# A change to a kernel

A Trainium2 kernel in raw Bass. Each change is traced through the code before it is run; then its result is given, and at the end why.

## The inputs

From the reference program:

~~~python
D_MODEL = 1024
BATCH = 1
SEQ = 256
DEPTH = 2
D_NSA = 512
D_LRU = 512
D_CONV = 512
D_MIX = D_NSA + D_LRU + D_CONV
HEAD_DIM = 64
N_HEADS = D_NSA // HEAD_DIM
N_KV = 2
N_REP = N_HEADS // N_KV
KV_W = N_KV * HEAD_DIM
L_CMP = 32
S_CMP = 16
CMP_HIDDEN = 256
L_SLC = 64
K_SEL = 16
WINDOW = 512
Q_BLOCK = 128
N_BRANCH = 3
ROPE_THETA = 10000.0
LRU_BLOCKS = 8
LRU_BLOCK_W = D_LRU // LRU_BLOCKS
LRU_CONV = 4
LRU_C = 8.0
CONV_K = 31
EPS = 1e-6
NEG = -1e30
FORCE = 1e4
COL_SIZES = (D_NSA, KV_W, KV_W, KV_W, KV_W, KV_W, KV_W, N_HEADS * N_BRANCH,
             D_NSA, D_LRU, D_LRU, D_CONV, D_CONV, D_CONV)
N_IN = D_NSA * 2 + KV_W * 6 + N_HEADS * N_BRANCH + D_LRU * 2 + D_CONV * 3
DEPTH_2 = 1
GRID_W = 64
CTX_LEN = 256
N_MOD = 6
MLA_HEADS = 4
MLA_Q_RANK = 256
MLA_KV_RANK = 128
MLA_NOPE = 128
MLA_ROPE = 64
MLA_V = 128
MLA_QK = MLA_NOPE + MLA_ROPE
ROPE_AXIS = MLA_ROPE // 2
ROPE_BASE = 10000.0
ML_HEADS = 4
ML_QK = 64
ML_V = 128
ML_CHUNK = 64
CONV_W = 3
PEER_HEADS = 8
def setup_inputs(seed=0):
    out = dict(first_inputs(seed))
    for name, value in second_inputs(seed + 1).items():
        if name != "x":
            out[name + "_2"] = value
    return out
def setup_inputs(seed=0):
    import zlib
    import numpy as np
    out = dict(_drawn_inputs(seed))
    spreads = {}
    factors = {'norm_g': 3.872,
     'b_gate': 8.0,
     'cmp_pos': 8.0,
     'lru_b_a': 8.0,
     'lru_b_i': 8.0,
     'conv_dw_b': 3.957,
     'conv_ln_g': 6.725,
     'conv_ln_b': 7.409,
     'final_g': 2.676,
     'b_ada_2': 5.685,
     'g_norm1_2': 8.0,
     'g_cq_2': 8.0,
     'g_ckv_2': 8.0,
     'g_qn_2': 8.0,
     'g_kn_2': 8.0,
     'b_igate_2': 64.0,
     'g_mlstm_2': 64.0,
     'g_norm2_2': 29.051}
    for name, (base, spread) in spreads.items():
        noise = np.random.default_rng([zlib.crc32(name.encode()), seed]).standard_normal(out[name].shape)
        drawn = base * np.exp(spread * noise) if base else spread * noise
        out[name] = __import__('jax').numpy.asarray(drawn.astype(out[name].dtype))
    for name, factor in factors.items():
        out[name] = (out[name] * factor).astype(out[name].dtype)
    return out
~~~

## The kernel

This version passes the check below. Parts that the changes do not touch are left out, as marked.

~~~python
from contextlib import ExitStack
import numpy as np
import concourse.bass as bass
from concourse import mybir
F32 = mybir.dt.float32
I32 = mybir.dt.int32
U32 = mybir.dt.uint32
ALU = mybir.AluOpType
ACT = mybir.ActivationFunctionType
AX = mybir.AxisListType
MUL, ADD, SUB, MAX, MIN = ALU.mult, ALU.add, ALU.subtract, ALU.max, ALU.min
P = 128
T = 256
NT = T // P
D = 1024
KT = D // P
# ... lines 17 to 19 left out
HEADS, KV, HD = 8, 2, 64
REP = HEADS // KV
WIDE = 512
FT = WIDE // P
NCMP, CMP_PAD, L_CMP, S_CMP, CMP_HID = 15, 16, 32, 16, 256
# ... lines 25 to 29 left out
MLA_H, NOPE, ROPE2, MLA_V = 4, 128, 64, 128
QK = NOPE + ROPE2
Q_RANK, KV_RANK = 256, 128
ML_H, ML_QK, ML_V = 4, 64, 128
# ... lines 34 to 38 left out
TILES = 2 * NT
SIDE = 32
# ... lines 41 to 58 left out
    inv = (np.float32(10000.0) ** (-np.arange(0, HD, 2, dtype=np.float32) / np.float32(HD)))
# ... lines 60 to 68 left out
    at, where = 0, {}
# ... lines 70 to 96 left out
class Events:
# ... lines 98 to 100 left out
    def sem(self, event):
        name = SEMAPHORE.get(event, event)
        if name not in self.sems:
            self.sems[name], self.value[name] = self.nc.alloc_semaphore(name), 0
# ... lines 105 to 115 left out
    def at(self, name, *key):
        return self.sem(name), self.counted[(name, *key)] if self.counted else 1
class Runs:
    def __init__(self, events, engine, name):
        self.events, self.engine, self.name = events, engine, name
        self.newest, self.met = None, {}
    def wait_ge(self, sem, value):
        if self.met.get(sem.name, 0) < value:
            self.engine.wait_ge(sem, value)
            self.met[sem.name] = value
# ... lines 126 to 128 left out
    def mark(self, ins, tell=None):
# ... lines 130 to 132 left out
    def mm(self, out, lhsT, rhs, start=True, stop=True, tell=None, **kw):
        ins = self.engine.matmul(out, lhsT, rhs, start=start, stop=stop, **kw)
        if tell:
            self.mark(ins, tell)
    def turn(self, out, a, ident, tell=None):
# ... lines 138 to 141 left out
    def tt(self, out, a, b, op, tell=None, settled=True):
        if settled:
            self.settle()
        return self.mark(self.engine.tensor_tensor(out, a, b, op), tell)
# ... lines 146 to 151 left out
    def stt(self, out, a, s, b, op0, op1, tell=None, settled=True):
# ... lines 153 to 155 left out
    def copy(self, out, a, tell=None, settled=True):
        if settled:
            self.settle()
        return self.mark(self.engine.tensor_copy(out, a), tell)
    def inverse(self, out, a, tell=None):
        self.settle()
        return self.mark(self.engine.reciprocal(out, a), tell)
    def total(self, out, a, op, tell=None):
        self.settle()
        return self.mark(self.engine.tensor_reduce(out, a, AX.X, op), tell)
    def fill(self, out, value, tell=None):
        return self.mark(self.engine.memset(out, value), tell)
    def scan(self, out, a, b, init, op0, op1, tell=None, settled=True):
# ... lines 169 to 171 left out
    def with_total(self, out, a, b, scale, init, op0, op1, total, tell=None):
# ... lines 173 to 175 left out
    def f(self, out, a, func, tell=None, settled=True, **kw):
        if settled:
            self.settle()
        return self.mark(self.engine.activation(out, a, func, **kw), tell)
    def copy(self, out, a, tell=None):
        self.settle()
        return self.mark(self.engine.copy(out, a), tell)
class Gp(Runs):
    def tt(self, out, a, b, op, tell=None):
        self.settle()
        return self.mark(self.engine.tensor_tensor(out, a, b, op), tell)
    def copy(self, out, a, tell=None):
        self.settle()
        return self.mark(self.engine.tensor_copy(out, a), tell)
# ... lines 190 to 197 left out
    def rotate(self, *rotation):
        self.rotation, self.newest = rotation, -1
    def take(self, *key):
        self.newest = (self.newest + 1) % len(self.rotation)
        bank = self.rotation[self.newest]
        if self.turns[bank]:
            self.pe.wait_ge(self.events.sem(f"bank{bank}_emptied"), self.turns[bank])
        self.turns[bank] += 1
        self.events.table[("bank of", *key)] = bank
        self.events.table[(f"bank{bank}_emptied", *key)] = self.turns[bank]
        return self.tiles[bank]
# ... lines 209 to 212 left out
    def tile(self, *key):
        return self.tiles[self.where(key)]
    def filled(self, *key):
        return (f"bank{self.where(key)}_filled", *key)
    def emptied(self, *key):
        return (f"bank{self.where(key)}_emptied", *key)
# ... lines 219 to 222 left out
        self.at = ev.at
# ... lines 224 to 229 left out
        self.banks = Banks(ev, self.pe, tiles)
        self.held = tiles[4:]
    def full(self, *key):
        return self.at(*self.banks.filled(*key))
    def taken(self, *key):
        return self.at(*self.banks.emptied(*key))
def wide(ap, shape):
    return ap.to_broadcast(shape)
# ... lines 238 to 242 left out
    def tile(name, shape, dt=F32):
        return stack.enter_context(nc.sbuf_tensor("cond_" + name, shape, dt))[:]
# ... lines 245 to 248 left out
    def tile(name, shape, dt=F32):
        return stack.enter_context(nc.sbuf_tensor(name, shape, dt))[:]
# ... lines 251 to 279 left out
LAYER_WEIGHTS = (
# ... lines 281 to 290 left out
WEIGHT_AT = {w[0]: i for i, w in enumerate(LAYER_WEIGHTS)}
LAYER_ADA = ((0, 1, 2, 3), (6, 7, 8, 9))
def weight(m, l, name):
    _, buffers, _, k, n = LAYER_WEIGHTS[WEIGHT_AT[name]]
    buffer = buffers[l]
    view = m["weights"][buffer][:, 0:k * n].rearrange("p (k n) -> p k n", k=k)
# ... lines 297 to 317 left out
        bank = c.banks.take("xT", l, tt, half)
# ... lines 319 to 323 left out
    bank = c.banks.take("gT", l)
# ... lines 325 to 332 left out
def block_squares(c, block, x, name, tt):
    act = c.act
    total, inverse, root = block_sums(c, name, tt)
    if name == "x":
        act.wait_ge(*c.taken("out0", DEPTH - 1, tt, 1))
# ... lines 338 to 344 left out
    act.f(root, inverse, ACT.Sqrt, tell=("block_root", name, tt))
def block_normed(c, block, x, name, tt):
    dve = c.dve
    total, inverse, root = block_sums(c, name, tt)
# ... lines 349 to 360 left out
        bank = c.banks.take("blockT", name, tt, half)
# ... lines 362 to 381 left out
def mix_product(c, m, name, o, t, n):
    view, landed = mix_weight(m, name)
    bank = c.banks.take(name, o)
    c.pe.wait_ge(*c.at(*landed))
# ... lines 386 to 392 left out
def first_tensor(c, m, block, K, l):
    pe, at, take, filled = c.pe, c.at, c.banks.take, c.banks.filled
    ident, hT, mixT, cond = K["ident"], m["hT"], m["mixT"], m["cond"]
    qT, kT, vr, S, PT, O = m["qT"], m["kT"], m["vr"], m["S"], m["PT"], c.held
    def by_feature(name, ch):
        view, landed = weight(m, l, name)
        bank = take(name, l, ch)
        pe.wait_ge(*at(*landed))
# ... lines 401 to 404 left out
    def by_token(name, tt, n=WIDE, l=l):
        view, landed = weight(m, l, name)
        bank = take(name, l, tt)
        pe.wait_ge(*at(*landed))
# ... lines 409 to 419 left out
    bank = take("vec", l)
# ... lines 421 to 429 left out
        bank = take("cond_vec")
# ... lines 431 to 435 left out
        bank = take(name, l)
# ... lines 437 to 443 left out
        bank = take("qT", l, ch)
# ... lines 445 to 451 left out
    bank = take("posT", l)
# ... lines 453 to 469 left out
    def compress(b):
        view, landed = weight(m, l, f"cmp{b}")
        bank = take("cmp_rows", l, b)
        pe.wait_ge(*at("blk_ready", l))
        pe.wait_ge(*at(*landed))
# ... lines 475 to 479 left out
        bank = take("cmp", l, b)
# ... lines 481 to 485 left out
        bank = take("kcT", l)
# ... lines 487 to 493 left out
        bank = take("vc", l)
# ... lines 495 to 500 left out
        banks = [take("scores", l, u + g) for g in range(KV)]
# ... lines 502 to 507 left out
        banks = [take("c_scores", l, u, g) for g in range(KV)]
# ... lines 509 to 513 left out
        bank = take("turned", l, u)
# ... lines 515 to 521 left out
        bank = take("turned", l, u)
# ... lines 523 to 545 left out
        bank = take("yT", l, qt)
# ... lines 547 to 551 left out
        bank = take(name, l)
# ... lines 553 to 555 left out
    def pointwise(ch):
        view, landed = weight(m, l, "pw2")
        bank = take("pw", l, ch)
        pe.wait_ge(*at(*landed))
# ... lines 560 to 564 left out
    def mix_out(key, parts, tt, n):
        bank = take(key, l, tt, n)
        for i in parts:
            view, landed = weight(m, l, f"out{i}")
            pe.wait_ge(*at(*landed))
# ... lines 570 to 573 left out
    def modulation(j):
        view, landed = weight(m, l, "ada" + "ABCD"[j])
        bank = take("ada", l, j)
        pe.wait_ge(*at(*landed))
        pe.wait_ge(*at("sT_ready", 0))
        for k in range(KT):
            g = k % 4
            pe.mm(bank[SIDE * g:SIDE * g + SIDE, :], cond["sT"][:, k, :], view[:, k, :], start=k < 4, stop=k >= 4,
                  tell=filled("ada", l, j) if k == KT - 1 else None, skip_group_check=True, tile_position=(0, SIDE * g))
    def modulation_turned(j):
        bank = take("mod", l, j)
        pe.wait_ge(*c.taken("ada", l, j))
# ... lines 586 to 666 left out
def load_weights(c, m, A, l, name):
# ... lines 668 to 671 left out
    for l0, (_, b0, product, _, _) in reversed(order[:here]):
        if b0[l0] == buffer:
            sp.wait_ge(*c.full(product[0], l0, *product[1:]))
            break
    src = A[f"ada{LAYER_ADA[l]['ABCD'.index(name[3:])]}" if name.startswith("ada") else f"layer{l}_{name}"]
    view, landed = weight(m, l, name)
# ... lines 678 to 699 left out
    sp, at, one = c.sp, c.at, slice(l, l + 1)
# ... lines 701 to 716 left out
def first_sync(c, m, block, K, A, l):
    sp, at = c.sp, c.at
# ... lines 719 to 739 left out
    if l + 1 == DEPTH:
        sp.wait_ge(*c.full("ada", l, 3))
# ... lines 742 to 761 left out
def mean_inverse(dve, out, sums, width, tell):
    dve.ts(out, sums, 1.0 / width, MUL, EPS, ADD)
    dve.inverse(out, out, tell=tell)
def first_vector_start(c, m, K):
    dve, at = c.dve, c.at
    for name in ("bd", "ubuf", "lbuf", "blk"):
        dve.fill(m[name], 0.0, tell=("bd_zeroed", 0) if name == "bd" else None)
    dve.fill(m["cond"]["sT"], 0.0, tell=("sT_zeroed", 0))
def positions_vector(c, m, K):
    dve, at = c.dve, c.at
# ... lines 772 to 780 left out
    for tt in range(NT):
# ... lines 782 to 791 left out
    dve, small = c.dve, m["small"]
# ... lines 793 to 802 left out
            dve.ts(m["hT"][:, kt, tt * P:tt * P + P], c.banks.tile("xT", l, tt, half)[:, k * P:k * P + P],
                   m["gT"][:, kt:kt + 1], MUL, tell=c.banks.emptied("xT", l, tt, half) if k == 3 else None,
                   settled=False)
# ... lines 806 to 810 left out
    dve, at, emptied = c.dve, c.at, c.banks.emptied
    tile, full = c.banks.tile, c.full
    hT, vec, mixT, cond = m["hT"], m["vec"], m["mixT"], m["cond"]
    fa, fb, fc, fd, conv, xc = m["fa"], m["fb"], m["fc"], m["fd"], m["conv"], m["xc"]
    ubuf, lbuf = m["ubuf"], m["lbuf"]
    def taps(out, src, row_w, row_b, first, end, tell=None):
# ... lines 817 to 830 left out
        taps(conv, ubuf, ROW_DW, ROW_DWB, first, end, tell=("conv_done", l) if end == DW_TAPS else None)
# ... lines 832 to 834 left out
    cos, sin, r1, r2, qr, kr, vr = (m[n] for n in ("cos", "sin", "r1", "r2", "qr", "kr", "vr"))
    def rotate(tt, out, src, g, i, bank_tell=None, tell=None):
# ... lines 837 to 847 left out
        dve.tt(v2, a, s4, MUL, tell=bank_tell)
# ... lines 849 to 851 left out
    def queries(tt, l=l):
        dve.wait_ge(*full("q", l, tt))
        rotate(tt, qr[:, tt, :].rearrange("p (i g d) -> p g i d", g=KV, d=HD), one_head(tile("q", l, tt)[:, :]), KV, REP,
               emptied("q", l, tt), ("q_rotated", l, tt))
    def compressed_rotated(tt, l=l):
        dve.wait_ge(*full("kvc", l, tt))
        bank = tile("kvc", l, tt)
        if tt == 0 and l:
            dve.wait_ge(*at("values_done", l - 1, len(UNITS) - 1))
        both = bank[:, :].rearrange("p (b s g d) -> p b s g d", b=2, s=2, d=HD)
# ... lines 862 to 900 left out
        dve.ts(sT, sT, 0.5, MUL, tell=("sT_ready", 0))
# ... lines 902 to 907 left out
    for tt in range(NT):
        dve.wait_ge(*full("kvw", l, tt))
        bank = tile("kvw", l, tt)
# ... lines 911 to 930 left out
    taps(xc, lbuf, ROW_LC, ROW_LCB, 0, LRU_TAPS, tell=("xc_ready", l))
    S, mx, PT, sums, coef = m["S"], m["mx"], m["PT"], m["sums"], m["coef"]
# ... lines 933 to 943 left out
        of = slice(qt * CMP_PAD, qt * CMP_PAD + CMP_PAD)
# ... lines 945 to 951 left out
        dve.tt(pc, pc, wide(mc.unsqueeze(2), [P, HEADS, CMP_PAD]), SUB, tell=("c_shifted", l, u))
# ... lines 953 to 1012 left out
    mean, inv, root, act, zc = r1, r2, yt[:, 0:T], m["conv_act"], m["zc"]
# ... lines 1014 to 1019 left out
        dve.tt(conv, conv, wide(mean.unsqueeze(1), [P, FT, T]), SUB, tell=("conv_centred", l))
# ... lines 1021 to 1023 left out
        dve.inverse(inv, inv, tell=("conv_inverse", l))
# ... lines 1025 to 1033 left out
        dve.stt(act, act, 1.0, conv, ADD, MUL, tell=("conv_act_ready", l))
# ... lines 1035 to 1042 left out
    def modulation(j):
        a = LAYER_ADA[l][j]
        dve.wait_ge(*full("mod", l, j))
        bias = wide(cond["vec"][:, R_ADA + 4 * a:R_ADA + 4 * a + 4].unsqueeze(2), [P, 4, 2])
        dve.tt(cond["mod"][:, 4 * a:4 * a + 4, :], tile("mod", l, j)[:, 0:8].rearrange("p (n a) -> p n a", a=2), bias, ADD,
               tell=emptied("mod", l, j))
# ... lines 1049 to 1124 left out
def first_scalar(c, m, block, x, l):
    act, at, emptied = c.act, c.at, c.banks.emptied
    tile, full = c.banks.tile, c.full
# ... lines 1128 to 1131 left out
    def squares(l, tt):
        if l:
            act.wait_ge(*c.taken("out0", l - 1, tt, 1))
# ... lines 1135 to 1200 left out
    def modulation(j):
        act.wait_ge(*full("ada", l, j))
        if j:
            act.wait_ge(*full("mod", l, j - 1))
        elif l:
            act.wait_ge(*full("mod", l - 1, 3))
        act.copy(cond["mod_rows"], tile("ada", l, j)[:, :], tell=emptied("ada", l, j))
# ... lines 1208 to 1241 left out
    for step in range(STEPS):
# ... lines 1243 to 1259 left out
        if l + 1 == DEPTH:
            for work in BLOCK_NORMS.get(step, ()):
                block_squares(c, block, x, *work)
    if l + 1 < DEPTH:
        squares(l + 1, 1)
        root(l + 1, 1)
# ... lines 1266 to 1277 stand in the diff
    buffer, col, k, n = MIX_WEIGHTS[name]
    view = m[buffer][:, col:col + k * n].rearrange("p (k n) -> p k n", k=k)
    return view, ("mix_ukv_in" if name == "ukv" else f"mix_{buffer}_in", name)
def second_memory(nc, stack):
    def tile(name, shape, dt=F32):
        return stack.enter_context(nc.sbuf_tensor("e_" + name, shape, dt))[:]
# ... lines 1284 to 1294 left out
def mix_memory(nc, stack, second, cond):
    def tile(name, shape, dt=F32):
        return stack.enter_context(nc.sbuf_tensor("m_" + name, shape, dt))[:]
# ... lines 1298 to 1321 left out
    flat = second["w_pq"].rearrange("p k n -> p (k n)")
    m["cq"] = flat[:, 0:NT * Q_RANK].rearrange("p (t n) -> p t n", t=NT)
    a = NT * Q_RANK
# ... lines 1325 to 1331 stand in the diff
    m["sides"] = second["diag"].rearrange("p b t -> p (b t)")[:, 0:TILES * 2 * ROWS2].rearrange("p (t a r) -> p t a r", t=TILES, a=2)
    m["tmp"] = second["rest"][:, 0:6 * TILES * 8].rearrange("p (i t c) -> p i t c", i=6, t=TILES)
    m["g_q"], m["g_k"] = second["cand"][:, 0:QK], second["hot"].rearrange("p i j -> p (i j)")[:, 0:QK]
    m["r1"], m["r2"] = (m["sides"].rearrange("p t a r -> p (t a r)")[:, i * 32 * MLA_H:(i + 1) * 32 * MLA_H]
# ... lines 1336 to 1354 left out
def mix_tensor(c, m, K):
    pe, at, take, filled = c.pe, c.at, c.banks.take, c.banks.filled
    ident, hTs = K["ident"], (m["hT_ctx"], m["hT"])
    def modulation(a):
        view, landed = mix_weight(m, f"ada{a}")
        bank = take("ada", a)
        pe.wait_ge(*at(*landed))
        for k in range(KT):
            g = k % 4
            pe.mm(bank[SIDE * g:SIDE * g + SIDE, :], m["sT"][:, k, :], view[:, k, :], start=k < 4, stop=k >= 4,
                  tell=filled("ada", a) if k == KT - 1 else None, skip_group_check=True, tile_position=(0, SIDE * g))
    def gate(a):
        bank = take("gate", a)
        pe.wait_ge(*c.taken("ada", a))
        pe.mm(bank[:, :], wide(K["fold"][:, 0:1], [P, P]), m["mod_rows"], tell=filled("gate", a))
    def fill(kind, o):
        if kind == "ada":
            modulation(o)
        elif kind == "gate":
            gate(o)
        else:
            by_token(kind, o, o if kind == "v" else NT + o, 512)
    def by_token(name, o, t, n):
        mix_product(c, m, name, o, t, n)
    def conv_input(o):
        view, landed = mix_weight(m, "qk")
        bank = take("qk", o)
        pe.wait_ge(*at(*landed))
# ... lines 1383 to 1414 left out
    def queries(i):
        view, landed = mix_weight(m, "uq")
        for half in range(2):
            bank = take("uq", i, half)
            pe.wait_ge(*at(*landed))
            for k in range(2):
                pe.mm(bank[:, 0:2 * QK], m["cqT"][:, k, i * P:i * P + P], view[:, k, half * 2 * QK:half * 2 * QK + 2 * QK],
                      start=k == 0, stop=k == 1, tell=filled("uq", i, half) if k else None)
    def keys_values(i):
        view, landed = mix_weight(m, "ukv")
        for half in range(2):
            bank = take("ukv", i, half)
            pe.wait_ge(*at(*landed))
            pe.mm(bank[:, :], m["ckvT"][:, i * P:i * P + P], view[:, 0, half * 512:half * 512 + 512],
                  tell=filled("ukv", i, half))
    def heads_turned(n):
        heads = m["both"][n % 2]
        bank = take("nope", n)
        pe.wait_ge(*at("heads_normed", n))
        for h in range(MLA_H):
            pe.turn(bank[:, h * P:h * P + P], heads[:, h, 0:NOPE], ident, tell=filled("nope", n) if h == MLA_H - 1 else None)
        bank = take("rope", n)
        for h in range(MLA_H):
            side = (h % 2) * ROPE2
            pe.mm(bank[side:side + ROPE2, h // 2 * P:h // 2 * P + P], heads[:, h, NOPE:QK], ident,
                  tell=filled("rope", n) if h == MLA_H - 1 else None)
    def columns():
        bank = take("lstm_cols")
        pe.wait_ge(*at("E_ready", 0))
        for i in range(TILES):
            pe.turn(bank[:, i * ROWS2:(i + 1) * ROWS2], m["G"][:, i * P:i * P + P], ident[0:ROWS2, 0:ROWS2])
        for i in range(NT):
# ... lines 1447 to 1490 stand in the diff
        self.values, self.out = c.banks.tiles[(4, 6)[tt]], c.banks.tiles[6:8]
    def att_scores(self, *heads):
        c, m, tt = self.c, self.m, self.tt
        banks = [c.banks.take("att_scores", tt, h) for h in heads]
        for bank, h in zip(banks, heads):
            c.pe.mm(bank[:, :], self.s["qnT"][:, h, :], m["knT"][:, h, :], start=True, stop=False)
        for bank, h in zip(banks, heads):
            side = slice((h % 2) * ROPE2, (h % 2) * ROPE2 + ROPE2)
            c.pe.mm(bank[:, :], m["qrT"][side, h // 2, tt * P:tt * P + P], m["krT"][side, h // 2, :], start=False, stop=True,
                    tell=c.banks.filled("att_scores", tt, h))
    def att_turned(self, h):
        c, tt, p_sb = self.c, self.tt, self.s["p_sb"]
        bank = c.banks.take("att_turned", tt, h)
        c.pe.wait_ge(*c.taken("att_scores", tt, h))
# ... lines 1505 to 1553 left out
    def mix_out(self, i, ks):
        c, m, tt = self.c, self.m, self.tt
        view, landed = mix_weight(m, f"out{i}" if (tt, i) != (1, 1) else "out1 again")
        c.pe.wait_ge(*c.at(*landed))
# ... lines 1558 to 1561 left out
        else:
            c.pe.wait_ge(*c.taken("lstmT", tt, ks[-1] // 2))
# ... lines 1564 to 1576 left out
def mix_load(c, m, A, name):
    sp = c.sp
    src = A[name if name.startswith("ada") else f"mix_{name.split()[0]}"]
    view, landed = mix_weight(m, name)
    sp.load(view.rearrange("p k n -> p (k n)"), src, *landed)
def mix_sync(c, m, K, A):
# ... lines 1583 to 1585 left out
    mix_load(c, m, A, "v")
    sp.load(m["g_q"], A["g_qn_2"].to_broadcast([P, QK]), "m_small_in", "g_q")
    sp.load(m["g_k"], A["g_kn_2"].to_broadcast([P, QK]), "m_small_in", "g_k")
# ... lines 1589 to 1598 stand in the diff
    hT, xn, ctx, mod, vec, small = m["hT"], m["xn"], m["ctx"], m["mod"], m["vec"], m["small"]
    taps = vec[:, R_CONV:R_END].rearrange("p (r c) -> p c r", c=4)
    dve.ts(m["convw"][:, 0:2, :], taps[:, 0:2, :], 0.5 * ML_QK ** -0.5, MUL)
# ... lines 1602 to 1623 left out
    def taken(o):
        dve.wait_ge(*full("qk", o))
        dst = qk_lat[:, o, 1:T + 1] if o < 4 else k_ctx[:, o - 4, 1:T + 1]
        dve.copy(dst, tile("qk", o)[:, 0:T], tell=emptied("qk", o))
# ... lines 1628 to 1643 left out
    def gate_rows(a):
        dve.wait_ge(*full("gate", a))
        dst = m["gt1"] if a < 6 else m["gt2"]
        cols = slice(a % 2 * 512, a % 2 * 512 + 512)
        dve.tt(dst[:, cols], tile("gate", a)[:, :], dst[:, cols], ADD, tell=emptied("gate", a))
# ... lines 1649 to 1657 left out
    for name, src, n_tiles, width, of in (("cq", cq, NT, Q_RANK, 0), ("ckv", ckv, TILES, KV_RANK, 12)):
        sums, root, inv = (small[:, of + i * 4:of + i * 4 + n_tiles] for i in range(3))
# ... lines 1660 to 1669 left out
    both = [m["sides"][:, :, a, :] for a in range(2)]
    for d in range(2):
        of = slice(d * SIDE, d * SIDE + ML_H)
# ... lines 1673 to 1690 left out
    F, G, M, E = m["F"], m["G"], m["M"], m["E"]
# ... lines 1692 to 1694 left out
    def sums(d):
# ... lines 1696 to 1705 left out
        dve.tt(G[side, :], m["gate_i"][side, :], F[side, :], SUB)
        dve.scan(order(M, 0), order(G, 0), order(G, 0), 0.0, MAX, MAX)
        dve.scan(order(M, 1), order(G, 1), order(G, 1), end(M, 0), MAX, MAX)
# ... lines 1709 to 1724 stand in the diff
        cos, sin = (wide(K[name][:, rope_tile * 32:rope_tile * 32 + 32].rearrange("p (a d) -> p a d", a=2)
                         .unsqueeze(1), shape) for name in ("cos2", "sin2"))
        dve.tt(r1, a, sin, MUL)
        dve.tt(r2, b, sin, MUL)
        dve.tt(a, a, cos, MUL)
# ... lines 1730 to 1756 stand in the diff
        if h + 1 < MLA_H:
            t.masked(h + 1)
            t.att_max(h + 1)
        for name, o in TILE_FILL.get(h, ()):
            if name == "gate":
# ... lines 1762 to 1771 stand in the diff
    t.mean_inverse()
    t.normed()
class TileOnVector:
# ... lines 1775 to 1777 left out
    def att_max(self, h):
        c, tt = self.c, self.tt
        at_h = self.m["small"][:, 40 + 2 * (h % 2):42 + 2 * (h % 2)]
        if h >= 2:
            c.dve.wait_ge(*c.taken("att_scores", tt, h - 2))
        c.dve.wait_ge(*c.full("att_scores", tt, h))
        c.dve.total(at_h[:, 0:1], c.banks.tile("att_scores", tt, h)[:, :], MAX)
        c.dve.ts(at_h[:, 1:2], at_h[:, 0:1], -QK ** -0.5, MUL, tell=("att_max", tt, h))
    def attention_out(self):
        c, tt = self.c, self.tt
        den = self.m["att_den"][:, tt, :]
        c.dve.wait_ge(*c.taken("att_scores", tt, MLA_H - 1))
        c.dve.inverse(den, den)
        c.dve.wait_ge(*c.at("att_values", tt, MLA_H - 1))
# ... lines 1792 to 1811 left out
    def lstm_summed(self, half):
        c, m, tt, dve = self.c, self.m, self.tt, self.c.dve
        hs = slice(2 * half, 2 * half + 2)
        num, a, b, d, small = self.s["hn"][:, hs], self.s["hs"][:, hs], self.s["ht"][:, hs], m["den"][:, hs], m["small"]
        raw, shape = num[:, :, :, ML_V], [P, 2, ML_V]
        totals, root = small[:, 44 + 2 * half:46 + 2 * half], small[:, 48 + 2 * half:50 + 2 * half]
        dve.wait_ge(*c.taken("lstm_out", tt, 2 * half + 1))
        dve.wait_ge(*c.full("lstm_out", tt, ML_H - self.s["W"].shape[1]))
# ... lines 1820 to 1828 left out
    def lstm_gated(self, half):
        c, m, tt, dve = self.c, self.m, self.tt, self.c.dve
        hs = slice(2 * half, 2 * half + 2)
        a, inv = self.s["hs"][:, hs], m["small"][:, 52 + 2 * half:54 + 2 * half]
# ... lines 1833 to 1835 left out
    def mixed(self):
        c, tt, xn = self.c, self.tt, self.s["xn"]
        for h in range(2):
            cols = slice(h * 512, h * 512 + 512)
# ... lines 1840 to 1842 left out
    def mean_inverse(self):
        c, tt, small = self.c, self.tt, self.m["small"]
        c.dve.wait_ge(*c.at("m_squares", "h2", tt))
        mean_inverse(c.dve, small[:, 58 + tt:59 + tt], small[:, 56 + tt:57 + tt], D, ("m_inverse", "h2", tt))
    def filled(self, to, half):
        c, m, tt = self.c, self.m, self.tt
        c.dve.wait_ge(*c.full("h2T", tt, half))
        for k in range(4):
            kt = 4 * half + k
            c.dve.ts(to[:, kt, tt * P:tt * P + P], c.banks.tile("h2T", tt, half)[:, k * P:k * P + P], m["scale2"][:, kt:kt + 1], MUL,
                     m["mod"][:, 24 + kt, 0:1], ADD, tell=c.banks.emptied("h2T", tt, half) if k == 3 else None, settled=False)
# ... lines 1854 to 1857 left out
def mix_scalar(c, m, K, x):
    act, at, emptied = c.act, c.at, c.banks.emptied
    tile, full = c.banks.tile, c.full
    small, sq, ctx, vec = m["small"], m["sq"], m["ctx"], m["vec"]
# ... lines 1862 to 1864 left out
    for name, src, n_tiles, width, of in (("cq", cq, NT, Q_RANK, 0), ("ckv", ckv, TILES, KV_RANK, 12)):
        sums, root, inv = (small[:, of + i * 4:of + i * 4 + n_tiles] for i in range(3))
        act.wait_ge(*c.taken("mla", TILES - 1))
# ... lines 1868 to 1878 left out
    def values(o):
        act.wait_ge(*full("v", o))
        act.f(m["v_ext"][:, o, :, 0:ML_V], tile("v", o)[:, :].rearrange("p (h d) -> p h d", h=ML_H), ACT.Copy,
              tell=emptied("v", o))
    values(0)
    values(1)
    def product(n):
        kind, i, _ = HEAD_WORK[n]
        heads = m["both"][n % 2]
        if n >= 2:
            act.wait_ge(*full("rope", n - 2))
        for half in range(2):
# ... lines 1891 to 1895 left out
            else:
                b4 = bank[:, :].rearrange("p (h e d) -> p h e d", h=2, e=2)
                act.copy(heads[:, to, 0:NOPE], b4[:, :, 0, :])
# ... lines 1899 to 1933 stand in the diff
                act.wait_ge(*full("o", o))
# ... lines 1935 to 1940 stand in the diff
    for h in range(MLA_H):
        if h + 1 < MLA_H:
            t.decays(h + 1)
            t.att_exp(h + 1)
        for name, o in TILE_FILL.get(h, ()):
            if name == "ada":
# ... lines 1947 to 1952 stand in the diff
    t.lstm_turned(0)
    t.lstm_turned(1)
    t.squares()
    t.root()
class TileOnScalar:
# ... lines 1958 to 1978 left out
    def decays(self, h):
# ... lines 1980 to 1982 left out
        c.act.wait_ge(*c.taken("lstm_cols"))
        if h >= W.shape[1]:
            c.act.wait_ge(*c.full("lstm_out", tt, h - W.shape[1]))
        work = sorted(((d, src) for d in range(2) for src in SOURCES[tt][d]), key=lambda w: w[1] != NT + tt)
# ... lines 1987 to 1998 left out
    def lstm_root(self, half):
        c, tt, small = self.c, self.tt, self.m["small"]
        c.act.wait_ge(*c.at("lstm_inverse", tt, half))
        c.act.f(small[:, 52 + 2 * half:54 + 2 * half], small[:, 48 + 2 * half:50 + 2 * half], ACT.Sqrt, tell=("lstm_root", tt, half))
    def lstm_turned(self, half):
        c, tt = self.c, self.tt
        c.act.wait_ge(*c.full("lstmT", tt, half))
        for e in range(2):
            h = 2 * half + e
            c.act.f(self.s["mixT"][:, 4 + h, :], c.banks.tile("lstmT", tt, half)[:, e * P:e * P + P], ACT.Copy,
                    scale=self.m["g_ml"][:, h:h + 1], tell=c.banks.emptied("lstmT", tt, half) if e else None)
# ... lines 2010 to 2017 left out
    def filled(self, to, half):
        c, m, tt = self.c, self.m, self.tt
        c.act.wait_ge(*c.full("h2T", tt, half))
        for k in range(4):
            kt = 4 * half + k
            c.act.f(to[:, kt, tt * P:tt * P + P], c.banks.tile("h2T", tt, half)[:, k * P:k * P + P], ACT.Identity,
                    scale=m["scale2"][:, kt:kt + 1], bias=m["mod"][:, 24 + kt, 0:1],
                    tell=c.banks.emptied("h2T", tt, half) if k == 3 else None)
BUFS, BATCH = TOPK, 4
# ... lines 2027 to 2030 left out
PER_TURN = BUFS // BATCH
# ... lines 2032 to 2043 left out
LAST_OF = {tile: max(k for k, t in enumerate(TURNS) if t[1] == tile) for tile in range(NT)}
FIRST_OF = {tile: min(k for k, t in enumerate(TURNS) if t[1] == tile) for tile in range(NT)}
# ... lines 2046 to 2067 left out
    def tile(name, shape, dt=F32):
        return stack.enter_context(nc.sbuf_tensor("e_" + name, shape, dt))[:]
# ... lines 2070 to 2078 left out
def peer_tensor(c, m, mix, K):
# ... lines 2080 to 2122 left out
    def quarter_turned(tt, q):
        tokens = slice(tt * P + q * SIDE, tt * P + q * SIDE + SIDE)
        for half in range(2):
            bank = take("h2q", tt, q, half)
            for k in range(4):
                for s in range(QUARTERS):
                    pe.mm(bank[s * SIDE:s * SIDE + SIDE, k * P:k * P + P], hT[:, 4 * half + k, tokens], ident,
                          skip_group_check=True, tile_position=(0, s * SIDE),
                          tell=filled("h2q", tt, q, half) if (k, s) == (3, QUARTERS - 1) else None)
    def add(g, c0, c1):
        k, batch = divmod(g, PER_TURN)
        tt = TURNS[k][1]
        first, last = (k, batch) == (FIRST_OF[tt], 0), (k, batch) == (LAST_OF[tt], PER_TURN - 1)
# ... lines 2136 to 2139 left out
        work = [(h, n) for h in range(2) for n in range(c0, c1)]
# ... lines 2141 to 2176 left out
    def mixers_after(step, *a):
# ... lines 2178 to 2189 left out
        elif step == "quarter":
            quarter_turned(1, *a)
    c.banks.leave(0)
    c.banks.leave(1)
# ... lines 2194 to 2203 stand in the diff
    later.att_scores(0)
    for g in range(BATCHES):
        route(routing_at(2 * g), "list")
# ... lines 2207 to 2230 left out
def peer_sync(c, m, mix, A, x, out):
    sp, at = c.sp, c.at
    sp.wait_ge(*c.full("rope", len(HEAD_WORK) - 1))
# ... lines 2234 to 2239 left out
    for tt in range(NT):
        for h in range(2):
            cols = slice(h * 512, h * 512 + 512)
# ... lines 2243 to 2245 left out
def peer_vector(c, m, mix, K, x):
# ... lines 2247 to 2308 left out
    def dots(g, c0, c1):
        tt = TURNS[g // PER_TURN][1]
        for n in range(c0, c1):
            j = PLACE[g] * BATCH + n
            dve.wait_ge(*at(f"uv_in{j}", g))
            if n == c0 and BEFORE[g] is not None:
                dve.wait_ge(*at("gelu_set", *last_part(BEFORE[g])))
            if g // PER_TURN == FIRST_OF[tt] and n == c0:
                dve.wait_ge(*c.taken("h2q", tt, QUARTERS - 1, 1))
# ... lines 2318 to 2320 left out
    def finish(tt):
        g = LAST_OF[tt] * PER_TURN + PER_TURN - 1
        for h in range(2):
            cols = slice(h * 512, h * 512 + 512)
            dve.wait_ge(*(at(f"uv_free{PLACE[g]}1", g) if h else at("sum_done", tt)))
# ... lines 2326 to 2376 left out
def peer_scalar(c, m, mix, K, x):
    act, at = c.act, c.at
    bank_k, bank_q = c.banks.tiles[0:2]
    def queries(k):
        act.wait_ge(*at("queries_done", k))
        if k:
            act.wait_ge(*at("scores_done", k - 1))
        act.copy(m["qT"], bank_q[:, 0:2 * P].rearrange("p (a t) -> p a t", a=2), tell=("qT_set", k))
# ... lines 2385 to 2395 left out
    def gelu(g, c0, c1):
        cols = slice(PLACE[g] * BATCH + c0, PLACE[g] * BATCH + c1)
        act.wait_ge(*at("dots_set", g, c0))
        act.f(m["act"][:, cols], m["dot"][:, cols], ACT.Gelu, tell=("gelu_set", g, c0))
        if BEFORE[g] is not None:
            for half in range(c0 // 2, (c1 + 1) // 2):
                act.wait_ge(*at(f"uv_free{PLACE[g]}{half}", BEFORE[g]))
# ... lines 2403 to 2411 left out
    def quarter_set(tt, q):
        for half in range(2):
            act.wait_ge(*c.full("h2q", tt, q, half))
            act.copy(m["h2q"][tt][q][:, half * 512:half * 512 + 512], c.banks.tile("h2q", tt, q, half),
                     tell=c.banks.emptied("h2q", tt, q, half))
# ... lines 2417 to 2447 left out
    def mixers_late(step, *a):
# ... lines 2449 to 2451 left out
            later.squares()
        elif step == "quarter":
            quarter_set(1, *a)
# ... lines 2455 to 2464 stand in the diff
    folded(0)
    for g in range(BATCHES):
        one, *others = parts_of_batch(g)
# ... lines 2468 to 2481 left out
def peer_gpsimd(c, m, A, x):
    pool, at = c.pool, c.at
    halves = A["experts"].rearrange("n (a d) -> (n a) d", a=2)
    def fetch(to, rows, of, *tell):
        ins = c.nc.gpsimd.indirect_dma_start(out=to, out_offset=None, in_=rows, in_offset=bass.IndirectOffsetOnAxis(ap=of, axis=0))
        c.events.tell(ins, *tell, by=16)
    for g in range(BATCHES):
# ... lines 2489 to 2494 stand in the diff
                pool.wait_ge(*c.full("lstm_scores", 1, ML_H - 1))
            if BEFORE[g] is None and PLACE[g] == 3 and n == 0:
                pool.wait_ge(*c.taken("h2T", 1, 1))
            if BEFORE[g] is not None:
                pool.wait_ge(*at(f"uv_free{PLACE[g]}{n // 2}", BEFORE[g]))
# ... lines 2500 to 2507 left out
    cols = slice(0, 512)
# ... lines 2509 to 2513 left out
def parts_of(nc, keep, A, out, counted):
    c = Core(nc, counted)
    _, where = constants()
# ... lines 2517 to 2525 left out
    with ExitStack() as stack:
        second = second_memory(nc, stack)
        with ExitStack() as inner:
            mix = mix_memory(nc, inner, second, cond)
# ... lines 2530 to 2611 left out
~~~

## The check

Each version is built for the chip and then run in the instruction-level simulator with its race detector on. The run must end, and the outputs must be finite and agree with the reference within bounds. A version can fail by a data race, a semaphore race, a deadlock, NaN or inf, wrong values, a read of memory that it has not written, or a refusal by the build. The simulator fills memory that was never written with NaN and refuses most reads of bytes that still belong to an earlier tile. The race detector takes semaphore waits and drains, with what follows from them, as order. Queue order serves between TensorE's matmuls and transposes, except in the row-tile case below; on another engine it does not order a compute instruction's write after an earlier compute instruction's read, whatever the distance. It also counts as data races, when nothing orders them, two engines on one PSUM bank and 32-partition quadrant, reads included; two matmuls from different row tiles of one tiling mode into one bank and quadrant; and two Pool instructions in which different Q7 cores both read or both write the same 16 partitions, the cores being counted from each operand's start partition. A wait on an engine's compute instruction covers its earlier compute instructions. Most reads of SBUF or PSUM bytes last written under another tensor's name are refused, padding included.

## Change 1, to the kernel above

~~~diff
--- before.py
+++ after.py
@@ -1266,12 +1266,12 @@
 MIX_WEIGHTS = {
     "mla": ("w0", 0, KT, B_QK + 16), "qk": ("w1", 0, KT, B_V - B_QK), "v": ("wo", 0, KT, 512),
     "uq": ("w0", 0, 2, MLA_H * QK), "ukv": ("w0", 2 * MLA_H * QK, 1, MLA_H * (NOPE + MLA_V)), "o": ("w1", 0, KT, 512),
-    "ada4": ("wo", 0, KT, 512), "ada5": ("w1", 0, KT, 512), "ada10": ("w0", 0, KT, 512), "ada11": ("wo", 0, KT, 512),
-    "out0": ("wo", 0, 4, D), "out1": ("w1", 0, 4, D), "out1 again": ("wo", 0, 4, D)}
+    "ada4": ("wo", 0, KT, 512), "ada5": ("wo", 0, KT, 512), "ada10": ("w0", 0, KT, 512), "ada11": ("w0", 0, KT, 512),
+    "out0": ("wo", 0, 4, D), "out1": ("w0", 0, 4, D), "out1 again": ("wo", 0, 4, D)}
 HEAD_WORK = ([("uq", 0, 0)] + [("ukv", i, i - NT if i >= NT else None) for i in range(TILES)] + [("uq", 1, 1)])
-HEAD_FILL = [[("v", 2)], [("v", 3)], [("o", 0)], [("o", 1)], [("ada", 4)], [("ada", 5), ("gate", 4)],
-             [("ada", 11), ("gate", 5)]]
-TILE_FILL = {0: [("ada", 10), ("gate", 11)], 1: [("gate", 10)]}
+HEAD_FILL = {0: [("v", 3)], 1: [("o", 0)], 2: [("ada", 4)]}
+TILE_FILL = {0: [("gate", 4), ("ada", 5)], 1: [("gate", 5), ("ada", 10)]}
+TILE_LATE = {2: [("gate", 10), ("ada", 11)], 3: [("gate", 11)]}
 SOURCES = [[(0, 1, 2), (0, 1, 2, 3)], [(0, 1, 2, 3), (0, 1, 3)]]
 ROWS2 = SIDE + ML_H
 def mix_weight(m, name):
@@ -1325,7 +1325,7 @@
     b = a + TILES * (KV_RANK + ROPE2)
     m["ckv"] = flat[:, a:b].rearrange("p (t n) -> p t n", t=TILES)
     heads = [flat[:, b:b + MLA_H * QK], m["ctx"][:, 0, 0:MLA_H * QK]]
-    m["both"] = [ap.rearrange("p (h d) -> p h d", h=MLA_H) for ap in heads]
+    m["both"] = [ap.rearrange("p (h d) -> p h d", h=MLA_H) for ap in reversed(heads)]
     m["cqT"] = m["ctx"][:, 1, 0:2 * T].rearrange("p (k t) -> p k t", k=2)
     m["ckvT"] = m["ctx"][:, 1, 2 * T:4 * T]
     m["sq4"] = m["sq"][:, 0:MLA_H * QK].rearrange("p (h d) -> p h d", h=MLA_H)
@@ -1447,44 +1447,63 @@
             of = (TILES + i) * ROWS2
             pe.turn(bank[:, of:of + ROWS2], m["E"][:, T + i * P:T + i * P + P], ident[0:ROWS2, 0:ROWS2],
                     tell=filled("lstm_cols") if i == NT - 1 else None)
-    for n in range(len(HEAD_WORK) + 1):
-        if n < len(HEAD_WORK):
-            kind, i, _ = HEAD_WORK[n]
-            if kind == "uq":
-                queries(i)
-            else:
-                keys_values(i)
-        if n:
-            heads_turned(n - 1)
-        for work in HEAD_FILL[n]:
+    def product(n):
+        kind, i, _ = HEAD_WORK[n]
+        if kind == "uq":
+            queries(i)
+        else:
+            keys_values(i)
+    last = len(HEAD_WORK) - 1
+    tile = TileOnTensor(c, m, K, 0)
+    product(0)
+    product(1)
+    fill("v", 2)
+    for n in range(last - 1):
+        heads_turned(n)
+        product(n + 2)
+        for work in HEAD_FILL.get(n, ()):
             fill(*work)
-        if n == 2:
+        if n == 1:
             columns()
-    pe.wait_ge(*c.taken("nope", len(HEAD_WORK) - 1))
-    pe.wait_ge(*c.taken("rope", len(HEAD_WORK) - 1))
-    tile = TileOnTensor(c, m, K, 0)
-    c.banks.rotate(0, 1, 2, 3, 5, 6, 7)
     tile.levels(0)
     tile.lstm_scores(0)
+    heads_turned(last - 1)
+    pe.wait_ge(*c.taken("nope", last - 1))
+    pe.wait_ge(*c.taken("rope", last - 1))
     tile.att_scores(0, 1)
     for h in range(MLA_H):
         if h + 1 < MLA_H:
             tile.levels(h + 1)
-            if h == 1:
-                tile.att_scores(2, 3)
             tile.lstm_scores(h + 1)
+        if h == 1:
+            tile.att_scores(2, 3)
         for work in TILE_FILL.get(h, ()):
             fill(*work)
         tile.att_turned(h)
         tile.outputs(h)
         tile.att_values(h)
+        for work in TILE_LATE.get(h, ()):
+            fill(*work)
+        if h == 2:
+            heads_turned(last)
+    c.banks.rotate(0, 1, 2, 3, 5)
     tile.attention_turned()
     tile.lstm_turned(0)
     tile.mix_out(0, range(4))
     tile.lstm_turned(1)
     tile.mix_out(1, range(2))
     tile.mix_out(1, range(2, 4))
+    c.banks.rotate(5)
+    take("o", 1)
+    output_gate(m, c, range(KT // 2))
     c.banks.rotate(2, 3)
+def output_gate(m, c, ks):
+    view, landed = mix_weight(m, "o")
+    bank = c.banks.tile("o", 1)
+    c.pe.wait_ge(*c.at(*landed))
+    for k in ks:
+        c.pe.mm(bank[:, :], m["hT"][:, k, P:2 * P], view[:, k, :], start=k == 0, stop=k == KT - 1,
+                tell=c.banks.filled("o", 1) if k == KT - 1 else None)
 class TileOnTensor:
     def __init__(self, c, m, K, tt):
         self.c, self.m, self.K, self.tt, self.s = c, m, K, tt, m["tile"][tt]
@@ -1589,10 +1608,14 @@
     sp.load(m["gt1"], A["b_ada_2"][:, 2 * D:3 * D].to_broadcast([P, D]), "m_small_in", "gt1")
     sp.load(m["gt2"], A["b_ada_2"][:, 5 * D:6 * D].to_broadcast([P, D]), "m_small_in", "gt2")
     for name, product in (("uq", ("mla", TILES - 1)), ("ukv", ("mla", TILES - 1)), ("o", ("qk", 3)),
-                          ("ada4", ("v", TILES - 1)), ("ada5", ("o", NT - 1)), ("ada11", ("ada", 4)),
-                          ("ada10", ("uq", NT - 1, 1)), ("out1", ("ada", 5)), ("out0", ("ada", 11))):
+                          ("ada4", ("v", TILES - 1)),
+                          ("ada10", ("uq", NT - 1, 1)), ("ada5", ("ada", 4)), ("out0", ("ada", 5)), ("ada11", ("ada", 10)),
+                          ("out1", ("ada", 11))):
         sp.wait_ge(*c.full(*product))
         mix_load(c, m, A, name)
+def head_small(m, n):
+    of = 24 if n % 2 == 0 else 0
+    return [m["small"][:, of + i * 4:of + i * 4 + 4] for i in range(3)]
 def mix_vector(c, m, K, x):
     dve, at, emptied = c.dve, c.at, c.banks.emptied
     tile, full = c.banks.tile, c.full
@@ -1709,16 +1732,23 @@
     sums(0)
     sums(1)
     dve.tt(E, F, M, ADD, tell=("E_sum", 0))
-    def head_norm(n, g, rope_tile):
-        heads, r1, r2 = m["both"][n % 2], m["r1"], m["r2"]
+    def head_mean(n):
+        sums, root, _ = head_small(m, n)
         dve.wait_ge(*at("head_squares", n))
-        mean_inverse(dve, small[:, 28:32], small[:, 24:28], QK, ("head_inverse", n))
+        mean_inverse(dve, root, sums, QK, ("head_inverse", n))
+    def head_norm(n):
+        kind, _, rope_tile = HEAD_WORK[n]
+        heads = m["both"][n % 2]
+        g = m["g_q"] if kind == "uq" else m["g_k"]
         dve.wait_ge(*at("head_root", n))
-        dve.tt(heads, heads, wide(small[:, 32:36].unsqueeze(2), [P, MLA_H, QK]), MUL)
+        dve.tt(heads, heads, wide(head_small(m, n)[2].unsqueeze(2), [P, MLA_H, QK]), MUL)
         dve.tt(heads, heads, wide(g.unsqueeze(1), [P, MLA_H, QK]), MUL,
                tell=("heads_normed", n) if rope_tile is None else None)
+    def head_rotated(n):
+        rope_tile = HEAD_WORK[n][2]
         if rope_tile is None:
             return
+        heads, r1, r2 = m["both"][n % 2], m["r1"], m["r2"]
         turn = heads[:, :, NOPE:QK].rearrange("p h (a e d) -> p h a e d", a=2, e=2)
         a, b = turn[:, :, :, 0, :], turn[:, :, :, 1, :]
         shape = [P, MLA_H, 2, 16]
@@ -1730,27 +1760,33 @@
         dve.tt(a, a, r2, SUB)
         dve.tt(b, b, cos, MUL)
         dve.tt(b, b, r1, ADD, tell=("heads_normed", n))
-    for n in range(len(HEAD_WORK) + 1):
-        if n:
-            kind, i, _ = HEAD_WORK[n - 1]
-            dst = m["tile"][i]["qnT"] if kind == "uq" else m["knT"][:, :, i * P:i * P + P]
-            dve.wait_ge(*full("nope", n - 1))
-            dve.copy(dst, tile("nope", n - 1)[:, :].rearrange("p (h t) -> p h t", h=MLA_H), tell=emptied("nope", n - 1))
-        if n < len(HEAD_WORK):
-            kind, i, rope_tile = HEAD_WORK[n]
-            head_norm(n, m["g_q"] if kind == "uq" else m["g_k"], rope_tile)
-        for name, o in HEAD_FILL[n]:
-            if name == "gate":
-                gate_rows(o)
-        if n == 2:
-            dve.wait_ge(*full("lstm_cols"))
-            bank = tile("lstm_cols")[:, 0:(TILES + NT) * ROWS2].rearrange("p (i r) -> p i r", r=ROWS2)
-            for d in range(2):
-                cols = bank[:, :, d * SIDE:d * SIDE + ML_H]
-                dve.copy(m["gcol"][:, d], cols[:, 0:TILES, :])
-                dve.copy(m["ecol"][:, :, :, d], cols[:, TILES:, :], tell=emptied("lstm_cols") if d else None)
+    def head_taken(n):
+        kind, i, _ = HEAD_WORK[n]
+        dst = m["tile"][i]["qnT"] if kind == "uq" else m["knT"][:, :, i * P:i * P + P]
+        dve.wait_ge(*full("nope", n))
+        dve.copy(dst, tile("nope", n)[:, :].rearrange("p (h t) -> p h t", h=MLA_H), tell=emptied("nope", n))
+    def columns():
+        dve.wait_ge(*full("lstm_cols"))
+        bank = tile("lstm_cols")[:, 0:(TILES + NT) * ROWS2].rearrange("p (i r) -> p i r", r=ROWS2)
+        for d in range(2):
+            cols = bank[:, :, d * SIDE:d * SIDE + ML_H]
+            dve.copy(m["gcol"][:, d], cols[:, 0:TILES, :])
+            dve.copy(m["ecol"][:, :, :, d], cols[:, TILES:, :], tell=emptied("lstm_cols") if d else None)
     t = TileOnVector(c, m, K, x, 0)
+    last = len(HEAD_WORK) - 1
+    head_mean(0)
+    head_norm(0)
+    head_rotated(0)
+    for n in range(last - 1):
+        head_mean(n + 1)
+        head_norm(n + 1)
+        head_rotated(n + 1)
+        head_taken(n)
+        if n == 1:
+            columns()
+    head_mean(last)
     t.masked(0)
+    head_taken(last - 1)
     t.att_max(0)
     t.scored(0)
     for h in range(MLA_H):
@@ -1762,10 +1798,18 @@
                 gate_rows(o)
         if h + 1 < MLA_H:
             t.scored(h + 1)
+        if h == 0:
+            head_norm(last)
+        if h == 1:
+            head_rotated(last)
+        if h == 2:
+            gate_rows(10)
+            head_taken(last)
         if h == MLA_H - 1:
             t.lstm_summed(0)
     t.attention_out()
     t.lstm_gated(0)
+    gate_rows(11)
     t.lstm_summed(1)
     t.lstm_gated(1)
     t.mixed()
@@ -1899,35 +1943,43 @@
                 act.copy(m["vm"][:, i, to, :], b4[:, :, 1, :], tell=emptied("ukv", i, half))
         if kind == "ukv":
             act.copy(heads[:, :, NOPE:QK], wide(ckv[:, i, KV_RANK:KV_RANK + ROPE2].unsqueeze(1), [P, MLA_H, ROPE2]))
-    def head_norm(n):
-        heads = m["both"][n % 2]
-        if n:
-            act.wait_ge(*at("heads_normed", n - 1))
+    def head_squares(n):
+        heads, sums = m["both"][n % 2], head_small(m, n)[0]
+        if n >= 2:
+            act.wait_ge(*at("heads_normed", n - 2))
         for h in range(MLA_H):
-            act.f(m["sq4"][:, h, :], heads[:, h, :], ACT.Square, accum_out=small[:, 24 + h:25 + h],
+            act.f(m["sq4"][:, h, :], heads[:, h, :], ACT.Square, accum_out=sums[:, h:h + 1],
                   tell=("head_squares", n) if h == MLA_H - 1 else None)
-        if n == 0:
-            act.wait_ge(*at("E_sum", 0))
-            act.f(m["E"], m["E"], ACT.Exp, scale=-1.0, tell=("E_ready", 0))
+    def head_root(n):
+        _, root, inv = head_small(m, n)
         act.wait_ge(*at("head_inverse", n))
-        act.f(small[:, 32:36], small[:, 28:32], ACT.Sqrt, tell=("head_root", n))
+        act.f(inv, root, ACT.Sqrt, tell=("head_root", n))
+    def rope_taken(n):
+        kind, i, _ = HEAD_WORK[n]
+        dst = m["qrT"] if kind == "uq" else m["krT"]
+        act.wait_ge(*full("rope", n))
+        act.copy(dst[:, :, i * P:i * P + P], tile("rope", n)[:, 0:2 * P].rearrange("p (h t) -> p h t", h=2),
+                 tell=emptied("rope", n))
     def modulation(a):
         act.wait_ge(*full("ada", a))
-        if a != HEAD_FILL[4][0][1]:
-            act.wait_ge(*full("gate", {5: 4, 11: 5, 10: 11}[a]))
+        if a != 4:
+            act.wait_ge(*full("gate", {5: 4, 10: 5, 11: 10}[a]))
         act.copy(m["mod_rows"], tile("ada", a)[:, :], tell=emptied("ada", a))
-    for n in range(len(HEAD_WORK) + 1):
-        if n < len(HEAD_WORK):
-            product(n)
-        if n:
-            kind, i, _ = HEAD_WORK[n - 1]
-            dst = m["qrT"] if kind == "uq" else m["krT"]
-            act.wait_ge(*full("rope", n - 1))
-            act.copy(dst[:, :, i * P:i * P + P], tile("rope", n - 1)[:, 0:2 * P].rearrange("p (h t) -> p h t", h=2),
-                     tell=emptied("rope", n - 1))
-        if n < len(HEAD_WORK):
-            head_norm(n)
-        for name, o in HEAD_FILL[n]:
+    last = len(HEAD_WORK) - 1
+    product(0)
+    head_squares(0)
+    act.wait_ge(*at("E_sum", 0))
+    act.f(m["E"], m["E"], ACT.Exp, scale=-1.0, tell=("E_ready", 0))
+    head_root(0)
+    product(1)
+    head_squares(1)
+    values(2)
+    for n in range(last - 1):
+        head_root(n + 1)
+        rope_taken(n)
+        product(n + 2)
+        head_squares(n + 2)
+        for name, o in HEAD_FILL.get(n, ()):
             if name == "v":
                 values(o)
             elif name == "o":
@@ -1935,6 +1987,8 @@
                 act.f(m["tile"][o]["o_gate"], tile("o", o)[:, :], ACT.Tanh, scale=0.5, tell=emptied("o", o))
             elif name == "ada":
                 modulation(o)
+    head_root(last)
+    rope_taken(last - 1)
     t = TileOnScalar(c, m, K, x, 0)
     t.decays(0)
     t.att_exp(0)
@@ -1947,6 +2001,9 @@
                 modulation(o)
         t.att_turned(h)
         t.outputs(h)
+        if h == 2:
+            modulation(11)
+            rope_taken(last)
     t.lstm_root(0)
     t.attention_turned()
     t.lstm_root(1)
@@ -2194,10 +2251,12 @@
     first.normed_turned()
     queries(0)
     scores(0)
-    for q in range(QUARTERS):
+    output_gate(mix, c, range(KT // 2, KT))
+    for q in range(QUARTERS - 1):
         quarter_turned(0, q)
     list_spread(0)
     weights_spread(0)
+    quarter_turned(0, QUARTERS - 1)
     queries(1)
     scores(1)
     c.banks.rotate(2, 3, 7)
@@ -2455,10 +2514,13 @@
     first.filled(m["hT"], 0)
     queries(0)
     scores(0)
-    for q in range(QUARTERS):
+    for q in range(QUARTERS - 1):
         quarter_set(0, q)
     soft(0)
+    act.wait_ge(*c.full("o", 1))
+    act.f(mix["tile"][1]["o_gate"], c.banks.tile("o", 1)[:, :], ACT.Tanh, scale=0.5, tell=c.banks.emptied("o", 1))
     weighted(0)
+    quarter_set(0, QUARTERS - 1)
     queries(1)
     scores(1)
     act.wait_ge(*at("spare_set", 0))
@@ -2489,6 +2551,8 @@
         if g % PER_TURN == 0:
             pool.wait_ge(*at("list_set", g // PER_TURN))
         for n in range(BATCH):
+            if BEFORE[g] is None and PLACE[g] == 1 and n == 0:
+                pool.wait_ge(*c.full("o", 1))
             if BEFORE[g] is None and PLACE[g] == 2 and n == 0:
                 pool.wait_ge(*at("att_values", 1, MLA_H - 1))
             if BEFORE[g] is None and PLACE[g] == 2 and n == BATCH - 1:
~~~

### Trace

1. The diff, hunk by hunk.
 - `MIX_WEIGHTS`: `ada5` moves to `wo`, `ada11` and `out1` to `w0`; `w1` keeps only `qk` and `o`. `HEAD_FILL`, `TILE_FILL` and `TILE_LATE` are re-dealt.
 - `m["both"]` is reversed: even n uses `ctx`, odd n uses `w_pq`.
 - Tensor: a two-deep head pipeline; item 5 is turned inside tile 0. The 7-bank `rotate` is removed, `rotate(0, 1, 2, 3, 5)` added, and `("o", 1)` is held open in bank 5.
 - Sync: new load order. `head_small` splits `small` into columns 24..35 and 0..11.
 - Vector and scalar: matching reorders, with `gate_rows(10)` and `gate_rows(11)` explicit.
 - Peer: the second half of `o`, quarter 3 later, Tanh on scalar, one more Pool wait.

2. Weight buffers. `wo` takes v, ada4, ada5, out0, each behind `full` of the previous reader: `("v", 3)`, `("ada", 4)`, `("ada", 5)`. `w0` takes uq and ukv, then ada10 behind `("uq", 1, 1)`, ada11 behind `("ada", 10)`, and out1 behind `("ada", 11)`. Does ada10 overwrite ukv weights? The ukv products are items 1 to 4 and the awaited uq is item 5. The Trainium skill's TensorE page states that matmuls start and complete in program order, so this closes. Sizes are 8*512 = 4*1024 = 4096 columns, which `w0` already held for ada10.

3. Could SP's order block? ada10's load needs item 5, issued at n=3, and ada4 (fill at n=2) was loaded earlier on `("v", 3)`, filled at n=0. ada5 is used at h=0, after item 5. out0 waits on ada5, ada11 on ada10 (h=1), out1 on ada11 (h=2, late). Each awaited product comes before the first user of the later load. No cycle.

4. `mod_rows`. Scalar writes it for 4, 5, 10, 11, with `{5: 4, 10: 5, 11: 10}` naming the previous gate. Each gate waits `taken("ada", a)`. Tensor issues gate 4, ada 5; gate 5, ada 10; gate 10, ada 11; gate 11. Every overwrite has its reader's wait.

5. Head pipeline, first trip. Scalar: product(0), squares(0), E, root(0), product(1), squares(1), values(2), root(1), rope_taken(0), product(2). Tensor issues uq 0, ukv 0 and v 2 before `heads_turned(0)`. Vector does mean, norm and rotate for 0, then for 1, then `head_taken(0)`. Every awaited instruction is earlier on its engine.

6. Middle trip, n=2. product(4) overwrites `both[0]` after `full("rope", 2)`; that matmul follows the nope turns and a wait on `heads_normed` 2. `head_squares(4)` rewrites columns 24..27, whose reader vector finished before `head_inverse` 2, awaited in `head_root(2)`. Column 32..35 is rewritten at root(4), after squares(4) waited `heads_normed` 2. Vector's root write 28..31 at mean(4) follows its wait on `head_root` 2. All closed.

7. Odd items use 0..11, formerly the cq statistics. The cq sums, roots and inverses go through vector and scalar before `cqT` exists. Scalar's write at `head_squares(1)` follows the cq square root, and inv 8..11 follows `head_inverse` 1, which vector issues after scaling cq. Ordered. ckv's 12..23 is disjoint, as is `att_max`'s 40..43.

8. Item 5 inside tile 0. Vector: mean(5), masked(0), head_taken(4), norm at h=0, rotate at h=1, taken at h=2. Does masked(0) before head_taken(4) deadlock? If it waits for decays(0), scalar reaches that after rope_taken(4), which needs only tensor's `heads_turned(4)`. Tensor waits for `taken("nope", 4)` after issuing that. No cycle. Tensor's `heads_turned(5)` at the end of h=2 needs `heads_normed` 5, issued at vector's h=1.

9. Tile 0's `att_scores(0, 1)` reads all key columns of `knT` and `krT` for heads 0 and 1, filled by ukv items 1 to 4; both `taken(..., last - 1)` waits cover those. Item 5 fills only tile 1's own `qnT` and `qrT` columns 128:256, disjoint from tile 0's read.

10. Banks in the tile loop. The removed `rotate(0, 1, 2, 3, 5, 6, 7)` excluded bank 4, which is `self.values` for tile 0. The rotation in force instead is set in left-out lines; a collision with bank 4 is not shown. With seven banks and one per take, the sequence L0, LS0, nope4, rope4, S0, S1, L1, LS1, gate4, ada5, T0, O0, L2, LS2, S2, S3, gate5, ada10, T1, O1, L3, LS3, T2, O2, gate10, ada11, nope5, rope5, T3, O3, gate11 makes each take wait for the one seven back. S2 needs LS1 (vector h=0), T2 needs S3 (`att_exp(3)`, scalar h=2 start), T3 needs LS3 (vector h=2, before `gate_rows(10)`). None waits for a later instruction.

11. After the loop, `rotate(0, 1, 2, 3, 5)` keeps takes out of 6 and 7, which are `self.out`. gate 11 may sit in either, read by vector after `lstm_gated(0)`. Whether `mix_out(0)` waits for it depends on left-out lines and on the phase of the rotation. This stays an open risk without a shown failure.

12. Output gate. `take("o", 1)` waits for bank 5's last reader. Matmuls k=0..3 run, then k=4..7 in the peer part, start only at 0, tell at 7. In between rotation is (2, 3) plus banks 0 and 1, so no printed `first_mm` clears bank 5. The read `m["hT"][:, k, P:2 * P]` is of columns 128:256; `first.filled` writes columns 0:128, so even a shared buffer is safe.

13. Reuse after that. `w1` stays with `o` until `full("o", 1)`, which Pool waits for at place 1. For `w0`, gathers follow `list_set`, derived from the h2 that needs `out1`'s product. Bank 5 is emptied by the Tanh before `weighted(0)`, which sum work follows.

14. Peer order: tensor quarters 0..2, list, weights, quarter 3; scalar quarters 0..2, soft, Tanh, weighted, quarter 3. Tensor's `o` completes before its quarters, so scalar's wait is met. `dots` waits for the last quarter's `emptied`, still valid. SP's `full("rope", 5)` now covers `both[1]` in `w_pq`, the last read there.

15. Weighing. Every printed wait chain closes. The riskiest new access is the split bank-5 accumulation with its late read of `hT`; it is closed by the disjoint columns and `take("o", 1)`. The remaining doubt is a bank conflict at 4, 6 or 7, or an alias of tile 0 memory with item 5's buffers, in lines left out. The forecast is a pass.

Verdict before the run: it passes the check (chance of passing: 69 in 100).

### Result

The version passed the check. It also gave the right result on a Trainium2 chip.

## Why change 1 passed

A near version failed with a data race:

~~~text
PsumBankConflict: PSUM bank conflict (core 0): Activation READ(bank7) and the earlier PE WRITE(bank7) both use PSUM bank 7, partitions 0-31, and nothing orders them: the earlier instruction is PE instruction #1565 and engine Activation is only synchronized with PE instructions through #1561.
Prior Instruction I-4318 :  PE Matmult out=[dt.float32@bank7_set:[[512, 128], [1, 512]]] in=[dt.float32@m_w0_set+1536:[[4096, 128], [1, 512]], dt.float32@m_mixT0_set+640:[[1024, 128], [1, 128]]] start_tensor_calc=False stop_tensor_calc=False tile_size=(128, 128) tile_position=(0, 0) 
[cut]
~~~

From that version to this one:

~~~diff
--- before.py
+++ after.py
@@ -1487,4 +1487,5 @@
         if h == 2:
             heads_turned(last)
+    c.banks.rotate(0, 1, 2, 3, 5)
     tile.attention_turned()
     tile.lstm_turned(0)
~~~

The riskiest place is the end of tile 0. `self.out` is `c.banks.tiles[6:8]`, so `mix_out` accumulates in banks 6 and 7 while the turned tiles still take banks from the rotation. The change drops `c.banks.rotate(0, 1, 2, 3, 5, 6, 7)` ahead of the loop, and the added `c.banks.rotate(0, 1, 2, 3, 5)` before `tile.attention_turned()` keeps the takes of the tile's tail out of 6 and 7.

The near version lacks only that line. Its message gives an Activation read of bank 7 against a PE write that reads `m_w0_set+1536` and `m_mixT0_set+640`. With `"out1": ("w0", 0, 4, D)`, 1536 = 1024 + 512 is k 1, second half, and 640 = 5 * 128 is mix chunk 5. So the writer is `mix_out(1, range(2))` into the second output bank. The message does not name the reader's tile; likely it is `lstm_turned(1)`, which scalar copies from a bank taken just before. Scalar is synchronized with PE only through #1561, and the write is #1565.

The rule comes from the message and the check: two engines on one PSUM bank and 32-partition quadrant need an order. The Trainium skill's PSUM page says the chip raises `PSUM_COLLISION` for such a pair. The near version on a chip: not run.

The trace in hindsight. Step 11 reached the deciding line: it says `rotate(0, 1, 2, 3, 5)` "keeps takes out of 6 and 7, which are `self.out`". It then left gate 11 open and did not follow the turned tiles, and step 15 ranked the split bank-5 accumulation as the riskiest access instead, so the real risk was met only in part.

The pass settles, for the simulated run, the doubts about banks 4, 6 and 7 and about gate 11. Step 10's seven-bank rotation, step 8's wait in `masked`, and step 13's `list_set` chain rested on left-out lines.

To carry over. When a change moves or drops a bank rotation, list the PSUM banks that fixed accumulators use and check that no tile taken during the accumulation can land in one of them, and that the reader of any tile taken there before is waited for.
